# Hymba block: RMS norm, gated convolution, linear recurrence, gating, output projection

A Trainium2 kernel in Tile, and a series of changes to it. Each change is traced through the code, then its result is given.

The kernel runs a list of steps: the input projections "l", "a" and "b" for two halves of the sequence, then the output projections "o". Each float32 operand of these projections is split into a high and a low F32R part, and the tensor engine forms three products per block into PSUM; the first steps use plain 2 by 2 blocks, partly through `plain`, and most later steps use seven products of block sums held in S and T tiles. Scalar, vector and gpsimd prepare those tiles and work off each result (convolution, recurrence, sigmoid gates, norms), partly through a queue of calls that `at` fills and `tick` runs. Prepared weight sums of the first half are stored to the DRAM tiles `sd` and loaded again for the second half. Tagged pools hold the buffers: a new tile of a tag waits until an old one has had its last access, and dependencies on tiles order the engines.

## The inputs

The reference program's inputs, by name, type and shape:

~~~text
x: float32 [1, 2048, 1024]
ln_g: float32 [1024]
w_in: float32 [1024, 6144]
conv_w: float32 [3, 1024]
lru_conv_w: float32 [4, 1024]
lru_conv_b: float32 [1024]
w_a: float32 [16, 64, 64]
b_a: float32 [1024]
w_i: float32 [16, 64, 64]
b_i: float32 [1024]
lam: float32 [1024]
conv_out_g: float32 [1024]
lru_out_g: float32 [1024]
w_out: float32 [2048, 1024]
final_g: float32 [1024]
~~~

## The kernel

This version passes the check below. Parts that the changes do not touch are left out, as marked.

~~~python
from contextlib import ExitStack
import numpy as np
import concourse.bass as bass
import concourse.bacc as bacc
import concourse.tile as tile
from concourse import mybir
from concourse.bass_utils import run_bass_kernel_spmd
from concourse.masks import make_identity
from concourse._compat import with_exitstack
F32 = mybir.dt.float32
F32R = mybir.dt.float32r
AF = mybir.ActivationFunctionType
ALU = mybir.AluOpType
P = 128
D = 1024
S = 2048
C = 512
NC = S // C
NB = C // P
KT = D // P
EPS = 1e-6
PE = mybir.EngineType.PE
R = 32
NR = 3 * R
LN_G, CW, LW, LB, BA, BI, CG, LG = 0, 8, 32, 64, 72, 80, 88, 96
NPAR = 104
GB, GC, GX, GG, GLX, GLG = 0, 8, 16, 24, 32, 40
@with_exitstack
def hymba_kernel(ctx: ExitStack, tc: tile.TileContext, x, xt, w_in, par, lamc, w_gate, w_out, final_g, out):
    nc = tc.nc
    tp_ = ctx.enter_context(tc.tile_pool(name="tset", bufs=1))
    sp = ctx.enter_context(tc.tile_pool(name="sset", bufs=7))
    rawp = ctx.enter_context(tc.tile_pool(name="rawp", bufs=8))
    work = ctx.enter_context(tc.tile_pool(name="work", bufs=1))
    const = ctx.enter_context(tc.tile_pool(name="const", bufs=1))
    small = ctx.enter_context(tc.tile_pool(name="small", bufs=1))
    psu = ctx.enter_context(tc.tile_pool(name="psu", bufs=5, space=bass.MemoryType.PSUM))
    pss = ctx.enter_context(tc.tile_pool(name="pss", bufs=2, space=bass.MemoryType.PSUM))
    psn = ctx.enter_context(tc.tile_pool(name="psn", bufs=1, space=bass.MemoryType.PSUM))
    dram = ctx.enter_context(tc.tile_pool(name="dram", bufs=1, space=bass.MemoryType.DRAM))
    yd = [dram.tile([NB, P, 2 * KT, P], F32, name=f"yd{c}") for c in range(NC)]
    rsd = [dram.tile([2, NB, 3 * KT, P], F32, name=f"rsd{h}") for h in range(2)]
    rsx = [dram.tile([NB, P], F32, name=f"rsx{c}") for c in range(2)]
    xnd = [dram.tile([KT, P, C], F32, name=f"xnd{c}") for c in range(2)]
    sd = [dram.tile([7, P, 2, C], F32, name=f"sd{n}") for n in range(3 * KT)]
    so = {(ph, m): dram.tile([7, P, 2, C], F32, name=f"so{ph}{m}") for ph in range(2) for m in range(NB)}
    td = {(t, j): dram.tile([4, P, C], F32, name=f"td{t}{j}") for t in (2, 3) for j in range(NB)}
    od = [dram.tile([P, D], F32, name=f"od{b}") for b in range(S // P)]
    def wt(tag, name, n=2 * C, dt=F32, bufs=1):
        return work.tile([P, n], dt, tag=tag, bufs=bufs, name=name)
    IG, O2, HL = 2, 2, 4
    def piece(name):
        return rawp.tile([P, C], F32, tag="raw", name=name)
    def aux(name):
        return small.tile([P, C], F32, tag="aux", bufs=4, name=name)
    lam = const.tile([P, KT], F32, name="lam")
    nc.sync.dma_start(lam, lamc)
    x0 = [None] * NB + [wt(tag, "x0", bufs=n) for tag, n in (("ig", IG), ("ig", IG), ("t", 1), ("r", 1))]
    pt = const.tile([P, NPAR], F32, name="pt")
    nc.scalar.dma_start(pt, par)
    ident = const.tile([P, P], F32, name="ident")
    make_identity(nc, ident)
    eps = const.tile([P, 1], F32, name="eps")
    nc.vector.memset(eps, EPS)
    warm = const.tile([P, 1], F32, name="warm")
    nc.scalar.activation(out=warm, in_=eps, func=AF.Exp)
    sel = [const.tile([P, NR], F32R, name=f"sel{n}") for n in range(2)]
# ... lines 68 to 75 left out
    inv_hd = const.tile([NR, 1], F32, name="inv_hd")
    nc.vector.memset(inv_hd[:2 * R], 1.0 / 64)
    nc.vector.memset(inv_hd[2 * R:], 1.0 / 128)
    hx = const.tile([P, KT, 4], F32, name="hx")
    hp = const.tile([P, KT, 2], F32, name="hp")
    hl = const.tile([P, KT], F32, name="hl")
    klam = const.tile([P, KT], F32, name="klam")
    nklam = const.tile([P, KT], F32, name="nklam")
    def make_klam():
        w = [small.tile([P, KT], F32, tag=f"kl{j}", name="kl") for j in range(4)]
# ... lines 86 to 90 left out
        return lambda: klam_rest(neg, s, s2, acc)
    def klam_rest(neg, s, s2, acc):
        nc.vector.tensor_scalar(out=acc, in0=s, scalar1=2.0, scalar2=None, op0=ALU.add)
        nc.vector.reciprocal(out=acc, in_=acc)
# ... lines 95 to 111 left out
    def at(slots, *fs):
        if slots == 0:
            for f in fs:
                f()
        else:
            due.append([slots, fs])
    def tick():
# ... lines 119 to 125 left out
        if work_on[0] is not None and next(work_on[0], 0) == 0:
            work_on[0] = None
    def tt(out, a, b, op, eng=None):
        (eng or nc.vector).tensor_tensor(out=out, in0=a, in1=b, op=op)
    def low(v, hl, eng=None):
        tt(hl[1], v, hl[0].bitcast(F32), ALU.subtract, eng)
    held = [None]
    def defer(f):
        if held[0] is None:
            f()
        else:
            held[0].append(f)
    def release():
        fs, held[0] = held[0] or (), None
        for f in fs:
            f()
    def s_tile(dst, i):
        t = sp.tile([P, 2, C], F32R, tag="s", name="s")
        dst[i] = (t[:, 0, :], t[:, 1, :])
        return t
    def s_plan(n, r, dst):
        a11, a12, a21, a22 = r
        t, tiles = {}, {}
        def add(i):
            if i == 2:
                t[2] = aux("s1")
                tt(t[2], a21, a22, ALU.add)
            elif i == 1:
                t[1] = aux("s2")
                tt(t[1], t[2], a11, ALU.subtract)
            elif i == 3:
                tt(a21, a11, a21, ALU.subtract)
            else:
                tt(t[1], a12, t[1], ALU.subtract)
        def val(i):
            return {0: a11, 1: t.get(1), 2: t.get(2), 3: a21, 4: a12, 5: t.get(1), 6: a22}[i]
        def hi(i):
            tiles[i] = s_tile(dst, i)
            nc.scalar.copy(dst[i][0], val(i))
        def lo(i, eng=None):
            low(val(i), dst[i], eng)
            if PLAIN <= n < 3 * KT:
                at(3 if eng else 2, lambda: nc.sync.dma_start(sd[n][i], tiles[i].bitcast(F32)))
        g = nc.gpsimd if PLAIN + 6 < n < 3 * KT else None
        return [lambda: (add(2), add(1)),
                lambda: (hi(0), lo(0, g), add(3)),
                lambda: defer(lambda: hi(1)),
                lambda: (defer(lambda: hi(3)), lo(1)),
                lambda: (hi(2), lo(3), add(5)),
                lambda: (hi(4), lo(4, g), lo(2)),
                lambda: defer(lambda: hi(5)),
                lambda: (hi(6), lo(6, g), lo(5))]
    PLAIN = 4
    ORDER = (0, 1, 3, 2, 4, 5, 6)
    AFTER = (0, 4, 5, 1, 3, 2, 6)
    BLOCKS = (1, 3, 0, 2)
    def s_loads(src, dst, order=ORDER, at_=ORDER):
        def one(i, q):
            tile_ = s_tile(dst, i)
            nc.sync.dma_start(tile_.bitcast(F32), src[q])
        return [lambda: None] + [lambda i=i, q=q: one(i, q) for i, q in zip(order, at_)]
    home = {i: i for i in range(7)}
    def t_tile(i, j):
        hi = tp_.tile([P, C], F32R, tag=f"th{home[i]}{j}", name="th")
        lo = tp_.tile([P, C], F32R, tag=f"tl{home[i]}{j}", name="tl")
        return hi, lo
    class TPrep:
        def __init__(self, j, r, dst):
            self.j, self.r, self.dst, self.t = j, r, dst, {}
        def val(self, i):
            b11, b12, b21, b22 = (self.r.get(n) for n in range(4))
            return {0: b11, 1: self.t.get(1), 2: self.t.get(2), 3: b12, 4: b21, 5: b22,
                    6: self.t.get(1)}[i]
        def hi(self, i, v=None):
            self.dst[i, self.j] = hl = t_tile(i, self.j)
            nc.scalar.copy(hl[0], self.val(i) if v is None else v)
        def lo(self, i, eng=None, v=None):
            low(self.val(i) if v is None else v, self.dst[i, self.j], eng)
    steps = [(kind, 0, k) for k in range(KT) for kind in "lab"]
    steps += [(kind, 1, k) for kind, k in zip("lablab", (0, 1, 1, 1, 0, 0))]
    steps += [(kind, 1, k) for k in range(2, KT) for kind in "lab"]
    steps += [("o", 0, m) for m in range(KT)]
    steps += [("o", 1, m) for m in (2, 3, 4, 5, 6, 7, 0, 1)]
    X_LATE = (0, 1)
    cols = {"l": (GLX, GLG), "a": (GC, GX), "b": (GB, GG)}
    def set_of(n):
        kind, h, _ = steps[n]
        return h + (2 if kind == "o" else 0)
    def opens(n):
        return n > 0 and set_of(n) != set_of(n - 1)
    def load_z(h, m, zr, wait):
        r = [piece("raw") for _ in range(4)]
        fs = []
        for i in range(2):
# ... lines 220 to 232 left out
            for q in range(2):
# ... lines 234 to 242 left out
                fs.append(lambda zz=zz, zq=zq: tt(zz, zz, zq, ALU.mult))
        if wait is not None:
            for i in range(2):
                at(max(wait + i, 1), *fs[2 * i:2 * i + 2])
        return r, fs
    def load_s(n, d=2):
        kind, h, k = steps[n]
        if kind == "o":
            return load_z(h, k, True, d)[0]
        r = [piece("raw") for _ in range(4)]
        r[1], r[2] = r[2], r[1]
        for i in range(2):
            for q in range(2):
                nc.sync.dma_start(r[2 * i + q], w_in[cols[kind][i] + k, q])
        return r
    hlc = [0]
    def hl_tile(name, n=1):
        hlc[0] += n
        return [wt("hl", name, dt=F32R, bufs=HL) for _ in range(n)]
    def hl_done(n):
        hlc[0] -= n
    place = [0]
    made = set()
    def may():
        p = place[0]
        if 8 <= p <= 12:
            return False
        return hlc[0] < (2 if p >= 20 or p <= 2 else 4)
    def w_blocks(t, j):
        k = j + (3 - t) * KT
        return [w_out[(k + i * NB) * P:(k + i * NB + 1) * P, q * C:(q + 1) * C]
                for i in range(2) for q in range(2)]
# ... lines 275 to 346 left out
    class Change:
# ... lines 348 to 354 left out
        def slot(self, q):
            (self.of_x if self.t == 1 else self.of_w)(q)
# ... lines 357 to 363 left out
        def get(self, i, j, dst):
            b = (0, None, None, None, 2, 3, None, 1)[i]
            self.r[i, j] = dst
            nc.sync.dma_start(dst, xnd[b % 2][j + b // 2 * NB])
        def pair(self, j):
            t2 = wt("hl", "traw", bufs=HL)
            self.get(0, j, t2[:, 0:C])
            self.get(7, j, t2[:, C:2 * C])
# ... lines 372 to 378 left out
        def sixth(self):
            for j in range(NB):
                tt(self.r[6, j], self.r[6, j], self.r[1, j], ALU.subtract)
            at(1, lambda: self.cut([(6, j) for j in range(NB)]))
# ... lines 383 to 415 left out
        def place(self, i):
            for j in range(NB):
                th, tl = self.dst[i, j] = t_tile(i, j)
                self.r[i, j] = tl.bitcast(F32)
                nc.sync.dma_start(self.r[i, j], td[self.t, j][(1, 2, 3, 6).index(i)])
        def load(self, n):
            for i, j in self.order[self.loaded:n]:
# ... lines 423 to 426 left out
    def norm_rows(b):
        junk = wt("u", "junk")
        ss = small.tile([P, 1], F32, tag="ss", bufs=4, name="ss")
        rs = small.tile([P, 1], F32, tag="rs", bufs=4, name="rs")
        nc.scalar.activation(out=junk, in_=x0[b], func=AF.Square, accum_out=ss)
        nc.scalar.activation(out=rs, in_=ss, func=AF.Sqrt, scale=1.0 / D, bias=eps)
        nc.vector.reciprocal(out=rs, in_=rs)
        nc.vector.tensor_scalar(out=x0[b], in0=x0[b], scalar1=rs, scalar2=0.0, op0=ALU.mult, op1=ALU.add)
    spun = [None]
    def spin(n):
        if spun[0] is None:
            spun[0] = psn.tile([P, 2 * KT * R], F32, tag="sums", name="spin")
        for _ in range(n):
            nc.tensor.transpose(spun[0][:, 0:P], ident, ident)
    def turn(c, kt, dst, act):
        pool, tag = ((pss, "s"), (psu, "u"))[act]
        tp = pool.tile([P, C], F32, tag=tag, name="tp")
        for b in range(NB):
            nc.tensor.transpose(tp[:, b * P:(b + 1) * P], x0[c * NB + b][:, kt * P:(kt + 1) * P], ident)
        nc.scalar.activation(out=dst, in_=tp, func=AF.Copy, scale=pt[:, LN_G + kt:LN_G + kt + 1])
    def second_half():
        rs, rst = [small.tile([P, R], F32, tag=f"rs{n}", name="rs4") for n in range(2)]
        nc.vector.memset(rs, 1.0)
        def rows(c, b, ss):
            t = wt("hl", "xrow", bufs=HL)
            r0 = ((2 + c) * NB + b) * P
            nc.sync.dma_start(t, x[r0:r0 + P, :])
            at(3, lambda: nc.scalar.activation(out=t, in_=t, func=AF.Square, accum_out=ss[:, b:b + 1]))
        def root(c, ss):
            def store():
                for q in range(P // R):
                    nc.sync.dma_start(rsx[c][:, q * R:(q + 1) * R], rst[q * R:q * R + NB, :])
            nc.scalar.activation(out=rs[:, 0:NB], in_=ss, func=AF.Sqrt, scale=1.0 / D, bias=eps)
            at(1, lambda: nc.vector.reciprocal(out=rs[:, 0:NB], in_=rs[:, 0:NB]))
            at(1, lambda: nc.vector.transpose(rst, rs))
            at(3, store)
        def cols(c, kt):
            t2 = wt("hl", "xcol", bufs=HL)
            rb, t = t2[:, 0:C], t2[:, C:2 * C]
            nc.sync.dma_start(rb.rearrange("p (b q) -> p b q", b=NB),
                              rsx[c].rearrange("(o b) p -> o b p", o=1).broadcast_to((P, NB, P)))
            nc.sync.dma_start(t, xt[kt * P:(kt + 1) * P, (2 + c) * C:(3 + c) * C])
            at(3, lambda: nc.vector.scalar_tensor_tensor(
                out=t, in0=t, scalar=pt[:, LN_G + kt:LN_G + kt + 1], in1=rb,
                op0=ALU.mult, op1=ALU.mult))
            at(5, lambda: nc.sync.dma_start(xnd[c][kt], t))
        free = [21 * k + s - 1 for k in range(KT) for s in (2, 15, 17, 20) if 21 * k + s > 20]
        ss = [small.tile([P, NB], F32, tag="ss4", bufs=2, name="ss4") for _ in range(2)]
        for c in range(2):
            for b in range(NB):
                at(free.pop(0) - 7, lambda c=c, b=b: rows(c, b, ss[c]))
            at(free[0] - 6, lambda c=c: root(c, ss[c]))
        for c in range(2):
            for kt in range(KT):
                at(free.pop(1) - 7, lambda c=c, kt=kt: cols(c, kt))
    normed = [False, False]
    sums, summed = [None], [0]
    def head_norms(h):
# ... lines 485 to 490 left out
        def split():
            nc.scalar.copy(rh, sm_)
            tt(rl, sm_, rh.bitcast(F32), ALU.subtract)
        def add():
            v["ps"] = pss.tile([P, C], F32, tag="s", name="norm_ps")[:NR, 0:KT * R]
            parts = [(n, q) for n in range(2) for q in (rh, rl)]
            for m, (n, q) in enumerate(parts):
                nc.tensor.matmul(v["ps"], sel[n], q[:, (1 - n) * KT * R:(2 - n) * KT * R],
                                 start=m == 0, stop=m == 3)
        def root():
            v["rs"] = aux("hn")[:NR, 0:KT * R]
            nc.vector.transpose(v["rs"], v["ps"])
            nc.scalar.activation(out=v["rs"], in_=v["rs"], func=AF.Sqrt, scale=inv_hd, bias=eps[:NR])
        def store():
            for w in range(3):
# ... lines 506 to 517 left out
    def head_sums(h, kt, y):
        if summed[0] == 0:
            sums[0] = psn.tile([P, 2 * KT * R], F32, tag="sums", name="sums")
# ... lines 521 to 527 left out
    def finish(d0, h, kt, y, sil, gain, to=None):
        z = sil if to is None else to
        def f1():
            nc.vector.scalar_tensor_tensor(out=z, in0=y, scalar=gain, in1=sil,
                                           op0=ALU.mult, op1=ALU.mult)
        def store():
            for i in range(2):
                nc.sync.dma_start(yd[2 * h + i][:, :, kt, :].rearrange("b p t -> p b t"),
                                  z[:, i * C:(i + 1) * C].rearrange("p (b t) -> p b t", b=NB))
# ... lines 537 to 539 left out
        at(d0 + 3, lambda: head_sums(h, kt, y))
    def silu(g, late=0, eng=None):
        sg = [None]
        def f1():
            sg[0] = wt("ig", "sg", bufs=IG)
            nc.scalar.activation(out=sg[0], in_=g, func=AF.Sigmoid)
        at(2 + late, f1)
        at(4 + late, lambda: tt(g, g, sg[0], ALU.mult, eng or nc.gpsimd))
    def load_gate_w(k):
        bd = aux("bd")[:, 0:2 * P].rearrange("p (h m) -> p h m", h=2)
        bh = small.tile([P, 2, P], F32R, tag="bh", name="bh")
        bl = small.tile([P, 2, P], F32R, tag="bl", name="bl")
        nc.sync.dma_start(bd, w_gate[k])
        def part():
            nc.gpsimd.tensor_scalar(out=bh, in0=bd, scalar1=1.0, scalar2=0.0, op0=ALU.mult, op1=ALU.add)
            nc.gpsimd.tensor_tensor(out=bl, in0=bd, in1=bh.bitcast(F32), op=ALU.subtract)
        at(3, part)
        return bh, bl
    LO, HI = slice(0, 64), slice(64, P)
    N2 = 2 * C
    def lru(h, k, late=0, early=0):
# ... lines 561 to 568 left out
        def c0():
            v["u"] = wt("u", "u")
            nc.scalar.activation(out=v["u"], in_=o1[:, 1:1 + N2], func=AF.Identity, scale=lw[0],
                                 bias=pt[:, LB + k:LB + k + 1])
        def cj(j):
            nc.vector.scalar_tensor_tensor(out=v["u"], in0=o1[:, 1 + j:1 + j + N2], scalar=lw[j],
                                           in1=v["u"], op0=ALU.mult, op1=ALU.add)
        def keep():
            if h == 0:
                nc.scalar.copy(hx[:, k, :], o1[:, N2:N2 + 4])
        def sth():
            v["st"] = st = hl_tile("st", 2)
            at(6, lambda: hl_done(2))
            for j, hi in enumerate((LO, HI)):
                nc.scalar.copy(st[j][hi], v["u"][hi])
# ... lines 584 to 589 left out
        def gates(i):
# ... lines 591 to 594 left out
            for j in range(2):
                ps.append(pss.tile([P, C], F32, tag="s", name="gate"))
# ... lines 597 to 605 left out
        def s0():
            tt(v["u"], v["i"], v["u"], ALU.mult)
        def s1():
            v["T"] = wt("ig", "T", bufs=IG)
            nc.scalar.activation(out=v["T"], in_=v["r"], func=AF.Tanh, scale=nklam[:, k:k + 1])
        def s1b():
            nc.scalar.activation(out=v["r"], in_=v["r"], func=AF.Exp, scale=klam[:, k:k + 1])
        def s2():
            nc.scalar.activation(out=v["T"], in_=v["T"], func=AF.Sqrt)
        def s3():
            nc.vector.scalar_tensor_tensor(out=v["u"], in0=v["r"], scalar=1.0, in1=v["u"],
                                           op0=ALU.add, op1=ALU.mult)
        def s4():
            tt(v["u"], v["T"], v["u"], ALU.mult)
# ... lines 620 to 626 left out
        def out_():
            finish(0, h, KT + k, v["r"], g, pt[:, LG + k:LG + k + 1], v["u"] if h == 0 and k == 0 else None)
        def gw():
            v["gw"] = load_gate_w(k)
        def put(which, bank, other):
            dst = {11: o1[:, 4:4 + C], 12: o1[:, 4 + C:4 + N2], 21: g[:, 0:C], 22: g[:, C:N2]}[which]
            combine(dst, bank, other)
            if other is RAW:
                return
            if which == 12:
                at(1, c0)
                at(2, lambda: cj(1), lambda: cj(2), keep, gw)
                at(3, lambda: cj(3))
                for slots, *fs in ((5 - early, sth), (6 - early, stl), (8, lambda: gates(0)), (8, lambda: sigs(0)),
                                   (10, lambda: gates(1)), (11 - h - early, lambda: sigs(1)), (12, s1, s0),
                                   (13, s1b), (14, s2, s3), (15, s4), (16, s5), (17, out_)):
                    at(slots + late, *fs)
            if which == 21:
                silu(g, late, nc.vector if late or not h else None)
        return put
    RAW = "raw"
# ... lines 648 to 656 left out
    def conv_a(h, k):
# ... lines 658 to 664 left out
        def m1():
            tcur["t"] = wt("t", "t")
            nc.scalar.activation(out=tcur["t"], in_=p[:, 2:2 + N2], func=AF.Copy, scale=cw[0])
        def mj(j):
            nc.vector.scalar_tensor_tensor(out=tcur["t"], in0=p[:, 2 + j:2 + j + N2], scalar=cw[j],
                                           in1=tcur["t"], op0=ALU.mult, op1=ALU.add)
        def keep():
            if h == 0:
                nc.scalar.copy(hp[:, k, :], p[:, 2 + N2:4 + N2])
        def put(which, bank, other):
            if which in (11, 12):
                combine(p[:, 4:4 + C] if which == 11 else p[:, 4 + C:4 + N2], bank, other)
            else:
                if which not in xx:
                    xx[which] = aux("xx")
                combine(xx[which], bank, other)
                if other is RAW:
                    return
            if which == 12:
                at(1, lambda: tt(p[:, 4 + C:4 + N2], p[:, 4 + C:4 + N2], xx[22], ALU.mult))
            if which == 21:
                tt(p[:, 4:4 + C], p[:, 4:4 + C], xx[21], ALU.mult)
                at(1, lambda: defer(m1))
                at(2, lambda: mj(1), lambda: mj(2), keep)
        return put
    def conv_b(h, k):
        g = wt("o2", "gb", bufs=O2)
        def put(which, bank, other):
            t = tcur["t"]
            if which == 11 and other is None:
                tt(t[:, 0:C], bank, t[:, 0:C], ALU.mult)
            elif which == 11:
                tt(other, bank, other, ALU.add)
                tt(t[:, 0:C], other, t[:, 0:C], ALU.mult)
            elif which == 12 and other is None:
                tt(t[:, C:N2], bank, t[:, C:N2], ALU.mult)
            elif which == 12:
                tt(other, bank, other, ALU.add)
                tt(t[:, C:N2], other, t[:, C:N2], ALU.mult)
            else:
                combine(g[:, 0:C] if which == 21 else g[:, C:N2], bank, other)
            if which == 21:
                silu(g, 0, None if h else nc.vector)
                finish(5 if h and k == KT - 1 else 6, h, k, t, g, pt[:, CG + k:CG + k + 1])
        return put
    fg = [None]
    sm_u2, sm_q1 = [None], [None]
    def outp(ph, m):
# ... lines 713 to 717 left out
        def load(i):
            tb = 2 * m + i
            xr[i] = wt("ig", "xr", bufs=IG) if i == 0 else wt("o2", "xr", bufs=O2)
            nc.sync.dma_start(xr[i], x[tb * P:(tb + 1) * P, :] if ph == 0 else od[tb])
# ... lines 722 to 726 left out
        def rows(first, i):
            load(i)
            first.append(row(i))
# ... lines 730 to 741 left out
        def fin(i):
# ... lines 743 to 750 left out
            ss = small.tile([P, 2], F32, tag="ss", bufs=4, name="ss")
            rs = small.tile([P, 1], F32, tag="rs", bufs=4, name="rs")
            def f1():
                nc.scalar.activation(out=xr[i], in_=ob[i], func=AF.Square, accum_out=rs)
                nc.scalar.activation(out=rs, in_=rs, func=AF.Sqrt, scale=1.0 / D, bias=eps)
            def f2():
                nc.vector.reciprocal(out=rs, in_=rs)
                nc.vector.scalar_tensor_tensor(out=ob[i], in0=ob[i], scalar=rs, in1=fg[0],
                                               op0=ALU.mult, op1=ALU.mult)
            def f3():
                (nc.sync if last else nc.gpsimd).dma_start(out[tb * P:(tb + 1) * P, :], ob[i])
# ... lines 762 to 764 left out
            at(5, f3)
        def put(which, bank, other):
            i, d = which // 10 - 1, which % 10 - 1
            combine(ob[i][:, d * C:(d + 1) * C], bank, other)
            if which == 12:
                fin(0)
            if which == 21:
                fin(1)
        half = [slice(d * C, (d + 1) * C) for d in range(2)]
        sq = [small.tile([P, 4], F32, tag="sq", bufs=2, name="sq") for _ in range(2)] if last else None
        def square(i, d, n):
            nc.scalar.activation(out=xr[i][:, half[d]], in_=ob[i][:, half[d]], func=AF.Square,
                                 accum_out=sq[i][:, n:n + 1])
        def bias(i):
            nc.vector.tensor_scalar(out=sq[i][:, 1:2], in0=sq[i][:, 0:1], scalar1=1.0 / D, scalar2=EPS,
                                    op0=ALU.mult, op1=ALU.add)
        def root(i):
            rs = sq[i][:, 3:4]
            nc.scalar.activation(out=rs, in_=sq[i][:, 2:3], func=AF.Sqrt, scale=1.0 / D, bias=sq[i][:, 1:2])
            nc.vector.reciprocal(out=rs, in_=rs)
        def store(i, d, eng):
            tb = 2 * m + i
            eng.dma_start(out[tb * P:(tb + 1) * P, half[d]], ob[i][:, half[d]])
        def scaled(i, d):
            nc.vector.scalar_tensor_tensor(out=ob[i][:, half[d]], in0=ob[i][:, half[d]], scalar=sq[i][:, 3:4],
                                           in1=fg[0][:, half[d]], op0=ALU.mult, op1=ALU.mult)
            store(i, d, nc.sync)
        def put_last(which, bank, other):
# ... lines 793 to 803 left out
            elif which == 12:
                square(0, 1, 2)
                bias(0)
                root(0)
                scaled(0, 0)
            else:
                square(1, 0, 2)
                scaled(0, 1)
                root(1)
                scaled(1, 0)
                nc.scalar.activation(out=ob[1][:, half[1]], in_=ob[1][:, half[1]], func=AF.Copy,
                                     scale=sq[1][:, 3:4])
                store(1, 1, nc.scalar)
        return put_last if last else put
    def mm(bank, S_, T_, i, j, start, stop, more=False, k=None):
        sh, sl = S_[i]
        th, tl = T_[i if k is None else k, j]
        js = slice(j * P, (j + 1) * P)
        for n, (a, b) in enumerate(((sh, th), (sh, tl), (sl, th))):
            nc.tensor.matmul(bank, a[:, js], b, start=start and n == 0, stop=stop and n == 2,
                             skip_group_check=more)
    def bank(s=False):
        if s:
            return pss.tile([P, C], F32, tag="s", name="bank")
        return psu.tile([P, C], F32, tag="u", name="bank")
    def sm(tag):
        return small.tile([P, C], F32, tag=tag, name=tag)
    N = len(steps)
    T = {}
    Sn = {}
    plan = {}
    consumer = {"l": lru, "a": conv_a, "b": conv_b, "o": outp}
    redone = [n for n, (kind, h, k) in enumerate(steps) if h == 1 and kind != "o" and
              0 < 3 * k + "lab".index(kind) < PLAIN]
    def load_next(n, d=2):
        if n < N:
            Sn[n] = {}
            kind, h, k = steps[n]
            src = None
            if kind == "o":
                src = so[h, k] if (h, k) in made else None
            elif h == 1 and n not in redone:
                src = sd[3 * k + "lab".index(kind)]
            order = {}
            if opens(n):
                order = dict(order=BLOCKS, at_=range(4) if kind == "o" else BLOCKS)
            elif opens(n - 1):
                order = dict(order=AFTER, at_=AFTER)
            plan[n] = s_loads(src, Sn[n], **order) if src is not None else s_plan(n, load_s(n, d), Sn[n])
    def prep(n, s):
        if n < N:
            plan[n][s]()
    ENG = mybir.EngineType
    g = nc.gpsimd
    with tc.manual_schedule(engines={ENG.PE, ENG.Activation, ENG.DVE, ENG.Pool, ENG.SP}):
        spin(34)
        klam_late = make_klam()
        Wr = [[piece("raw") for _ in range(4)] for _ in range(2)]
        tr = [{} for _ in range(NB)]
        raw0 = [wt("hl", "traw", bufs=HL) for _ in range(NB)]
        for j in range(NB):
            for i in range(2):
                tr[j][2 * i] = raw0[j][:, i * C:(i + 1) * C]
        def get_w(m, i):
            half, q = divmod(i, 2)
            nc.sync.dma_start(Wr[m][i], w_in[cols[steps[m][0]][half] + steps[m][2], q])
        def get_x(kt):
            nc.sync.dma_start(tr[kt % NB][kt // NB * 2], xt[kt * P:(kt + 1) * P, 0:C])
        for f, *v in ((get_w, 0, 0), (get_x, 0), (get_w, 0, 2), (get_x, 1), (get_x, 2), (get_x, 3),
                      (get_w, 0, 1), (get_x, 4), (get_w, 0, 3), (get_x, 5), (get_x, 6), (get_x, 7),
# ... lines 874 to 877 left out
        xh = [[tp_.tile([P, C], F32, tag=f"{t}2{b}", name="xh") for t in ("th", "tl")] for b in range(NB)]
# ... lines 879 to 883 left out
        S0 = {}
        def s_hi(m, i, eng=None):
            if m == 1 and i == 3:
                Sp[m][i] = t_tile(1, 3)
            else:
                t = s_tile(Sp[m], i)
                if m == 0:
                    S0[i] = t
            if eng is None:
                nc.scalar.copy(Sp[m][i][0], Wr[m][i])
            else:
                eng.tensor_scalar(out=Sp[m][i][0], in0=Wr[m][i], scalar1=1.0, scalar2=None, op0=ALU.mult)
        def s_lo(m, i, eng=None):
            low(Wr[m][i], Sp[m][i], eng)
        def gain(kt):
            return pt[:, LN_G + kt:LN_G + kt + 1]
        def raw_hi(kt, eng=None):
            i, j = kt // NB * 4, kt % NB
            T[i, j] = t_tile(i, j)
            if eng is None:
                nc.scalar.activation(out=T[i, j][0], in_=tr[j][i // 2], func=AF.Copy, scale=gain(kt))
            else:
                eng.tensor_scalar(out=T[i, j][0], in0=tr[j][i // 2], scalar1=gain(kt), scalar2=None, op0=ALU.mult)
        def raw_lo(kt):
            i, j = kt // NB * 4, kt % NB
            nc.vector.scalar_tensor_tensor(out=T[i, j][1], in0=tr[j][i // 2], scalar=gain(kt),
                                           in1=T[i, j][0].bitcast(F32), op0=ALU.mult, op1=ALU.subtract)
        s_hi(0, 0, nc.vector)
        raw_hi(0, nc.vector)
        s_lo(0, 0)
        s_hi(0, 2)
        raw_lo(0)
        s_lo(0, 2)
        for kt in range(1, NB):
            raw_hi(kt)
            raw_lo(kt)
        s_hi(0, 1)
        s_lo(0, 1)
        raw_hi(4)
        raw_lo(4)
        s_hi(0, 3)
        s_lo(0, 3)
        for kt in range(NB + 1, 2 * NB):
            raw_hi(kt)
            raw_lo(kt)
        for i in (0, 2, 1, 3):
            s_hi(1, i)
            s_lo(1, i)
        klam_late()
        def products(m, cc, part, j, ts, spread=False):
            a, b = ((cc[n], Sp[m][2 * n + part]) for n in range(2))
            t = T[ts[part], j]
            order = ((a, 0, 0), (b, 0, 0), (a, 1, 0), (b, 1, 0), (a, 0, 1), (b, 0, 1)) if spread else (
                (a, 0, 0), (a, 0, 1), (a, 1, 0), (b, 0, 0), (b, 0, 1), (b, 1, 0))
            for n, ((bk, s), w, v) in enumerate(order):
                first = part == 0 and j == 0 and (n < 2 if spread else n % 3 == 0)
                last = part == 1 and j == NB - 1 and n % 3 == 2
                nc.tensor.matmul(bk, s[w][:, j * P:(j + 1) * P], t[v], start=first, stop=last,
                                 skip_group_check=True)
        raw = [[bank(), bank()] for _ in range(2)]
        for part in range(2):
            for j in range(NB):
                products(0, raw[0], part, j, (0, 4), j == 0)
        for b in range(NB, 2 * NB):
            norm_rows(b)
        lru0 = lru(0, 0)
        lru0(11, raw[0][0], RAW)
        lru0(21, raw[0][1], RAW)
        rs0, rest = [small.tile([P, NB], F32, tag="ss4", bufs=2, name="ss0") for _ in range(2)]
        def squares(b, eng=None):
            for n in range(2):
                v, acc = xh[b][n], (rs0, rest)[n][:, b:b + 1]
                if eng is None:
                    nc.scalar.activation(out=v, in_=v, func=AF.Square, accum_out=acc)
                else:
                    eng.scalar_tensor_tensor(out=v, in0=v, scalar=1.0, in1=v, op0=ALU.mult, op1=ALU.mult,
                                             accum_out=acc)
        squares(0)
        squares(1)
        squares(2, nc.vector)
        def second(j):
            for n, tag in ((1, "tl6"), (3, "th6")):
                tr[j][n] = tp_.tile([P, C], F32, tag=f"{tag}{j}", name="traw")
            for i in range(2):
                turn(1, j + i * NB, tr[j][2 * i + 1], i)
            B12 = T[3, j] = t_tile(3, j)
            nc.scalar.copy(B12[0], tr[j][1])
            Tp[j].hi(5)
            low(tr[j][1], B12)
            Tp[j].lo(5)
        for part in range(2):
            for j in range(NB):
                if part == 1 and j > 1:
                    second(j - 2)
                products(1, raw[1], part, j, (0, 4))
        squares(3)
        tt(rs0, rs0, rest, ALU.add)
        nc.scalar.activation(out=rs0, in_=rs0, func=AF.Sqrt, scale=1.0 / D, bias=eps)
        nc.vector.reciprocal(out=rs0, in_=rs0)
        conv0 = conv_a(0, 0)
        conv0(21, raw[1][1], RAW)
        def roots():
            ps = pss.tile([P, C], F32, tag="s", name="rsb")
            for b in range(NB):
                nc.tensor.transpose(ps[:, b * P:(b + 1) * P], rs0[:, b:b + 1].broadcast_to((P, P)), ident)
            rsb[0] = sm("rr")
            nc.scalar.copy(rsb[0], ps)
        def scaled(j):
            for i in (0, 4):
                v = tr[j][i // 2]
                nc.vector.scalar_tensor_tensor(out=v, in0=v, scalar=gain(j + i), in1=rsb[0],
                                               op0=ALU.mult, op1=ALU.mult)
                Tp[j].hi(i)
        def scaled_lo(j):
            for i in (0, 4):
                Tp[j].lo(i)
        Wr.append(load_s(2))
        for i in range(4):
            nc.sync.dma_start(sd[0][i], S0[i].bitcast(F32))
        c12, c22 = bank(), bank()
        for j in range(NB):
            if j + 2 < NB:
                second(j + 2)
            for cc, n in ((c12, 0), (c22, 2)):
                mm(cc, Sp[0], T, n, j, j == 0, False, k=3)
                mm(cc, Sp[0], T, n + 1, j, False, j == NB - 1, k=5)
                if j == 1 and n == 0:
                    roots()
                    lru0(11, None, rsb[0])
                    lru0(21, None, rsb[0])
            if j >= 1:
                scaled(j - 1)
        scaled(3)
        lru0(22, c22, None)
        lru0(12, c12, None)
        second_half()
        bits = []
        def bit(j):
            b11, b12, b21, b22 = (tr[j][n] for n in range(4))
            def copy(i, v):
                T[i, j] = t_tile(i, j)
                nc.scalar.copy(T[i, j][0], v)
            return [lambda: tt(b11, b12, b11, ALU.subtract),
                    lambda: (copy(2, b11), tt(b12, b22, b12, ALU.subtract)),
                    lambda: (tt(b22, b22, b11, ALU.subtract), low(b11, T[2, j])),
                    lambda: (copy(1, b22), last(j), low(b22, T[1, j]))]
        t6 = {}
        def last(j):
            t6[j] = aux("t6") if j == 3 else sm(("q1", "u2", "rr")[j])
            tt(t6[j], tr[j][2], tr[j][3], ALU.subtract)
        for j in range(NB):
            bits += bit(j)
        def do_bits(n):
            for f in bits[:n]:
                f()
            del bits[:n]
        def plain(m, order, after):
            cc = {}
            for s, which in enumerate(order):
                cc[which] = bank()
                aa, (ku, kl) = (0, 2)[which // 10 - 1], ((0, 4), (3, 5))[which % 10 - 1]
                for part in range(2):
                    tick()
                    after(2 * s + part)
                    for j in range(NB):
                        mm(cc[which], Sp[m], T, aa + part, j, part == 0 and j == 0,
                           part == 1 and j == NB - 1, k=(ku, kl)[part])
                yield which, cc[which]
        def after1(s):
            if s < 2:
                for i in (2 - 2 * s, 3 - 2 * s):
                    s_hi(2, i)
                for i in (2 - 2 * s, 3 - 2 * s):
                    s_lo(2, i)
            if s % 2 == 0:
                scaled_lo(s // 2)
            do_bits(2)
            if s == 2:
                conv0(11, raw[1][0], rsb[0])
                conv0(22, kept[22], None)
        kept = {}
        for which, b in plain(1, (22, 12), after1):
            kept[which] = b
        conv0(12, kept[12], None)
        conv0(21, None, rsb[0])
        Wr.append(load_s(3))
        def after2(s):
            if s in (0, 4):
                scaled_lo(2 + s // 4)
            if s % 2 == 0:
                s_hi(3, (2, 3, 0, 1)[s // 2])
            do_bits(1)
            if s % 2 == 0:
                s_lo(3, (2, 3, 0, 1)[s // 2])
            if s > 5:
                for j in (2 * s - 12, 2 * s - 11):
                    T[6, j] = t_tile(6, j)
                    nc.scalar.copy(T[6, j][0], t6[j])
        put = conv_b(0, 0)
        for which, b in plain(2, (22, 12, 11, 21), after2):
            put(which, b, None)
        load_next(4)
        def after3(s):
            if s in (1, 2, 3, 4, 6, 7):
                prep(4, (0, 1, 2, 3, 0, 4, 5)[s - 1])
            if s >= 6:
                js = (2 * s - 12, 2 * s - 11)
                for j in js:
                    T[3, j] = t_tile(3, j)
                    nc.scalar.copy(T[3, j][0], tr[j][1])
                for j in js:
                    low(tr[j][1], T[3, j])
                at(s - 5, lambda: [low(t6[j], T[6, j]) for j in js])
        put = lru(0, 1)
        for which, b in plain(3, (11, 12, 22, 21), after3):
            if which == 12:
                kept[0] = b
            else:
                put(which, b, None)
        put(12, kept[0], None)
        load_next(5)
        pend = None
        for n in range(PLAIN, N):
            kind, h, k = steps[n]
            S_ = Sn[n]
            last = n + 1 == N
            new = not last and set_of(n + 1) != set_of(n)
            soon = n + 2 < N and set_of(n + 2) != set_of(n + 1)
            put = lru(h, k, 2) if opens(n) and kind == "l" else consumer[kind](h, k)
            if n == 3 * KT + 6:
                work_on[0] = jobs()
            if opens(n):
                cc = {}
                for s, (which, i, t) in enumerate(((12, 1, 5), (22, 3, 5), (11, 1, 4), (21, 3, 4),
                                                   (11, 0, 0), (12, 0, 7), (22, 2, 7), (21, 2, 0))):
                    tick()
                    change.slot(8 + s)
                    if s in (0, 3, 4, 6):
                        prep(n + 1, (3, 4, 5, 6)[(0, 3, 4, 6).index(s)])
                    first = which not in cc
                    if first:
                        cc[which] = bank()
                    for j in range(NB):
                        mm(cc[which], S_, T, i, j, first and j == 0, not first and j == NB - 1, k=t)
                    if not first:
                        put(which, cc[which], None)
                    if s == 4:
                        load_next(n + 2, 4)
                continue
            late = opens(n - 1)
            bk = {}
            slots = (0, 6) + ORDER[1:] if not late else AFTER
            if kind != "o" and n > 1 and opens(n - 2):
                slots = (0, 3, 1, 6, 2, 4, 5)
            for s in range(6 if late else 8 if new or last else 7):
# ... lines 1139 to 1178 left out
                if i == 6 and not late and s < 4:
                    if pend is not None:
                        S6, B, put0, u20 = pend
                        alone = B is None
                        if alone:
                            B = bank()
# ... lines 1185 to 1220 left out
            if new:
                T = T2
# ... lines 1223 to 1226 left out
_OUT_SHAPE = (1, S, D)
def _columns(a):
    a = np.asarray(a).reshape(-1, KT, P)
    return a.transpose(2, 0, 1).reshape(P, -1)
def kernel(**inputs):
# ... lines 1232 to 1254 left out
    for name, v in host.items():
        v = np.ascontiguousarray(v)
        arrays[f"in_{name}_dram"] = v
        args.append(nc.dram_tensor(f"in_{name}_dram", v.shape, mybir.dt.from_np(v.dtype),
                                   kind="ExternalInput").ap())
    args.append(nc.dram_tensor("out_0_dram", (S, D), F32, kind="ExternalOutput").ap())
# ... lines 1261 to 1265 left out
~~~

## The check

Each version is built for the chip and then run in the instruction-level simulator with its race detector on. The run must end, and the outputs must be finite and agree with the reference within bounds. A version can fail by a data race (a PSUM bank conflict among them), a semaphore race, a deadlock, NaN or inf, wrong values, a read of memory that it has not written, or a refusal by the build. The simulator fills memory that was never written with NaN and refuses most reads of bytes that still belong to an earlier tile. Tile gives a tile its slot at its first write; tiles of one tag take their slots in the order in which the code first writes them, while other ready work may be reordered; a deadlock over slots is found when the kernel is built.

## Change 1, to the kernel above

~~~diff
--- before.py
+++ after.py
@@ -842,7 +842,7 @@
             src = None
             if kind == "o":
                 src = so[h, k] if (h, k) in made else None
-            elif h == 1 and n not in redone:
+            elif h == 1 and (k > 0 or kind == "l"):
                 src = sd[3 * k + "lab".index(kind)]
             order = {}
             if opens(n):
@@ -922,7 +922,7 @@
         raw_hi(4)
         raw_lo(4)
         s_hi(0, 3)
-        s_lo(0, 3)
+        s_lo(0, 3, g)
         for kt in range(NB + 1, 2 * NB):
             raw_hi(kt)
             raw_lo(kt)
~~~

The change makes load_next read every second-half step from sd except the "a" and "b" steps of k 0, and moves the s_lo(0, 3) subtraction to gpsimd. Two things are to be checked: whether every slice of sd that load_next reads, sd[3] included, has been written earlier, and whether the low half of Sp[0][3] is complete before the matmuls and the store to sd[0] read it.

`steps` holds ("l", 0, 1) at index 3 and ("l", 1, 1) at index 24 + 3 = 27. `redone` covers positions 1 to 3, since it asks for `0 < 3 * k + "lab".index(kind) < PLAIN` with PLAIN = 4, so it names steps 27, 28 and 29. The new test `(k > 0 or kind == "l")` still leaves out "a" and "b" of k 0, but it admits step 27, whose source becomes sd[3 * 1 + 0] = sd[3].

The stores are the loop over `sd[0][i]` and the one in `lo` under `if PLAIN <= n < 3 * KT`, whose lowest n is 4. Step 3 runs through `plain(3, ...)` on four blocks made by `s_hi(3, ...)` and `s_lo(3, ...)`, so its seven sums are not formed. `s_loads` then fetches seven slices of sd[3] that hold only the NaN fill.

`s_lo(0, 3, g)` is one gpsimd subtraction on SBUF tiles. The part 1 matmuls of `products` and the store of S0[3] read that same tile later in the code, so they wait for it. The NaN comes from sd[3] alone.

Verdict: it produces NaN or inf.

Result: the version produced NaN or inf.

~~~text
NonfiniteError: sd3_97 has 131072 nan elements, 100%
~~~

## Change 2, to the kernel above

~~~diff
--- before.py
+++ after.py
@@ -443,7 +443,11 @@
         tp = pool.tile([P, C], F32, tag=tag, name="tp")
         for b in range(NB):
             nc.tensor.transpose(tp[:, b * P:(b + 1) * P], x0[c * NB + b][:, kt * P:(kt + 1) * P], ident)
-        nc.scalar.activation(out=dst, in_=tp, func=AF.Copy, scale=pt[:, LN_G + kt:LN_G + kt + 1])
+        g = pt[:, LN_G + kt:LN_G + kt + 1]
+        if act:
+            nc.scalar.activation(out=dst, in_=tp, func=AF.Copy, scale=g)
+        else:
+            nc.vector.tensor_scalar(out=dst, in0=tp, scalar1=g, scalar2=None, op0=ALU.mult)
     def second_half():
         rs, rst = [small.tile([P, R], F32, tag=f"rs{n}", name="rs4") for n in range(2)]
         nc.vector.memset(rs, 1.0)
@@ -470,7 +474,7 @@
                 out=t, in0=t, scalar=pt[:, LN_G + kt:LN_G + kt + 1], in1=rb,
                 op0=ALU.mult, op1=ALU.mult))
             at(5, lambda: nc.sync.dma_start(xnd[c][kt], t))
-        free = [21 * k + s - 1 for k in range(KT) for s in (2, 15, 17, 20) if 21 * k + s > 20]
+        free = [21 * k + s - 2 for k in range(KT) for s in (2, 15, 17, 20) if 21 * k + s > 20]
         ss = [small.tile([P, NB], F32, tag="ss4", bufs=2, name="ss4") for _ in range(2)]
         for c in range(2):
             for b in range(NB):
@@ -949,18 +953,6 @@
         lru0 = lru(0, 0)
         lru0(11, raw[0][0], RAW)
         lru0(21, raw[0][1], RAW)
-        rs0, rest = [small.tile([P, NB], F32, tag="ss4", bufs=2, name="ss0") for _ in range(2)]
-        def squares(b, eng=None):
-            for n in range(2):
-                v, acc = xh[b][n], (rs0, rest)[n][:, b:b + 1]
-                if eng is None:
-                    nc.scalar.activation(out=v, in_=v, func=AF.Square, accum_out=acc)
-                else:
-                    eng.scalar_tensor_tensor(out=v, in0=v, scalar=1.0, in1=v, op0=ALU.mult, op1=ALU.mult,
-                                             accum_out=acc)
-        squares(0)
-        squares(1)
-        squares(2, nc.vector)
         def second(j):
             for n, tag in ((1, "tl6"), (3, "th6")):
                 tr[j][n] = tp_.tile([P, C], F32, tag=f"{tag}{j}", name="traw")
@@ -976,7 +968,11 @@
                 if part == 1 and j > 1:
                     second(j - 2)
                 products(1, raw[1], part, j, (0, 4))
-        squares(3)
+        rs0, rest = [small.tile([P, NB], F32, tag="ss4", bufs=2, name="ss0") for _ in range(2)]
+        for b in range(NB):
+            for n in range(2):
+                v, acc = xh[b][n], (rs0, rest)[n][:, b:b + 1]
+                nc.scalar.activation(out=v, in_=v, func=AF.Square, accum_out=acc)
         tt(rs0, rs0, rest, ALU.add)
         nc.scalar.activation(out=rs0, in_=rs0, func=AF.Sqrt, scale=1.0 / D, bias=eps)
         nc.vector.reciprocal(out=rs0, in_=rs0)
@@ -1004,16 +1000,22 @@
         for j in range(NB):
             if j + 2 < NB:
                 second(j + 2)
+            if j == 2:
+                roots()
+                lru0(11, None, rsb[0])
+                lru0(21, None, rsb[0])
+                scaled(0)
+                scaled(1)
+            if j == 3:
+                scaled_lo(0)
+                scaled(2)
+                scaled_lo(1)
+                scaled(3)
+                scaled_lo(2)
+                scaled_lo(3)
             for cc, n in ((c12, 0), (c22, 2)):
                 mm(cc, Sp[0], T, n, j, j == 0, False, k=3)
                 mm(cc, Sp[0], T, n + 1, j, False, j == NB - 1, k=5)
-                if j == 1 and n == 0:
-                    roots()
-                    lru0(11, None, rsb[0])
-                    lru0(21, None, rsb[0])
-            if j >= 1:
-                scaled(j - 1)
-        scaled(3)
         lru0(22, c22, None)
         lru0(12, c12, None)
         second_half()
@@ -1050,14 +1052,9 @@
                            part == 1 and j == NB - 1, k=(ku, kl)[part])
                 yield which, cc[which]
         def after1(s):
-            if s < 2:
-                for i in (2 - 2 * s, 3 - 2 * s):
-                    s_hi(2, i)
-                for i in (2 - 2 * s, 3 - 2 * s):
-                    s_lo(2, i)
-            if s % 2 == 0:
-                scaled_lo(s // 2)
+            s_hi(2, (2, 3, 0, 1)[s])
             do_bits(2)
+            s_lo(2, (2, 3, 0, 1)[s])
             if s == 2:
                 conv0(11, raw[1][0], rsb[0])
                 conv0(22, kept[22], None)
@@ -1068,8 +1065,6 @@
         conv0(21, None, rsb[0])
         Wr.append(load_s(3))
         def after2(s):
-            if s in (0, 4):
-                scaled_lo(2 + s // 4)
             if s % 2 == 0:
                 s_hi(3, (2, 3, 0, 1)[s // 2])
             do_bits(1)
@@ -1079,6 +1074,7 @@
                 for j in (2 * s - 12, 2 * s - 11):
                     T[6, j] = t_tile(6, j)
                     nc.scalar.copy(T[6, j][0], t6[j])
+                    low(t6[j], T[6, j])
         put = conv_b(0, 0)
         for which, b in plain(2, (22, 12, 11, 21), after2):
             put(which, b, None)
@@ -1093,7 +1089,6 @@
                     nc.scalar.copy(T[3, j][0], tr[j][1])
                 for j in js:
                     low(tr[j][1], T[3, j])
-                at(s - 5, lambda: [low(t6[j], T[6, j]) for j in js])
         put = lru(0, 1)
         for which, b in plain(3, (11, 12, 22, 21), after3):
             if which == 12:
~~~

The change regroups the squares, roots, scaled and scaled_lo calls, gives half of turn's evacuations to vector, lowers the free slots by one, and moves low(t6[j], T[6, j]) into after2. Two things are to be checked: whether the "hl" tiles of rows and cols get slots without a circular wait, and whether tr[j][1] has its last read before T[6, j][1] takes tag tl6{j}.

`free[0]` is now 21 + 2 - 2 = 21, so the first `rows` call is queued by `at` with 14 slots. The tiles of `raw0` in "hl" are read last in the 16 entries of `bits`, which `after1` (4 x 2) and `after2` (8 x 1) empty by the twelfth tick. `rows` asks after that, and also after the point below.

`second(0)` puts `tr[0][1]` under tag tl60, in a pool with `bufs=1`. `T[6, 0]` names its low half tl60 too. At s = 6 of `after2`, the eleventh tick, `low(t6[j], T[6, j])` is that half's first write, on vector. `tr[0][1]` is still read by `low(tr[j][1], T[3, j])` in `after3` at s = 6, eight ticks on, also on vector.

`tc.manual_schedule` lists `ENG.DVE`, so vector keeps the code's order, and the Trainium skill's TensorE page calls its queue strict FIFO. The write waits for the one slot, the slot waits for the later read, and the read stands behind the write. The circle is closed.

Verdict: it deadlocks.

Result: the version deadlocked.

~~~text
DeadlockException: Deadlock detected!
Tile p_1209 (needed by I-1270, InstMemset from kernel.py::665) is waiting for a slot of tag 'o1' of pool 'work' (bufs=1); all of that tag's slots are held by xl_1033.
Tile tl_976 (needed by I-978, InstTensorTensor from kernel.py::129) is waiting for a slot of tag 'tl60' of pool 'tset' (bufs=1); all of that tag's slots are held by traw_475.
If the tiles on a line above must be live at the same time, raise bufs= for their tag or give some of them another tag.
  line 1256, in kernel: with tile.TileContext(nc) as tc:
~~~

## Change 3, to the kernel above

~~~diff
--- before.py
+++ after.py
@@ -443,7 +443,11 @@
         tp = pool.tile([P, C], F32, tag=tag, name="tp")
         for b in range(NB):
             nc.tensor.transpose(tp[:, b * P:(b + 1) * P], x0[c * NB + b][:, kt * P:(kt + 1) * P], ident)
-        nc.scalar.activation(out=dst, in_=tp, func=AF.Copy, scale=pt[:, LN_G + kt:LN_G + kt + 1])
+        g = pt[:, LN_G + kt:LN_G + kt + 1]
+        if act:
+            nc.scalar.activation(out=dst, in_=tp, func=AF.Copy, scale=g)
+        else:
+            nc.vector.tensor_scalar(out=dst, in0=tp, scalar1=g, scalar2=None, op0=ALU.mult)
     def second_half():
         rs, rst = [small.tile([P, R], F32, tag=f"rs{n}", name="rs4") for n in range(2)]
         nc.vector.memset(rs, 1.0)
@@ -470,7 +474,7 @@
                 out=t, in0=t, scalar=pt[:, LN_G + kt:LN_G + kt + 1], in1=rb,
                 op0=ALU.mult, op1=ALU.mult))
             at(5, lambda: nc.sync.dma_start(xnd[c][kt], t))
-        free = [21 * k + s - 1 for k in range(KT) for s in (2, 15, 17, 20) if 21 * k + s > 20]
+        free = [21 * k + s + 2 for k in range(KT) for s in (2, 15, 17, 20) if 21 * k + s > 20]
         ss = [small.tile([P, NB], F32, tag="ss4", bufs=2, name="ss4") for _ in range(2)]
         for c in range(2):
             for b in range(NB):
@@ -949,18 +953,6 @@
         lru0 = lru(0, 0)
         lru0(11, raw[0][0], RAW)
         lru0(21, raw[0][1], RAW)
-        rs0, rest = [small.tile([P, NB], F32, tag="ss4", bufs=2, name="ss0") for _ in range(2)]
-        def squares(b, eng=None):
-            for n in range(2):
-                v, acc = xh[b][n], (rs0, rest)[n][:, b:b + 1]
-                if eng is None:
-                    nc.scalar.activation(out=v, in_=v, func=AF.Square, accum_out=acc)
-                else:
-                    eng.scalar_tensor_tensor(out=v, in0=v, scalar=1.0, in1=v, op0=ALU.mult, op1=ALU.mult,
-                                             accum_out=acc)
-        squares(0)
-        squares(1)
-        squares(2, nc.vector)
         def second(j):
             for n, tag in ((1, "tl6"), (3, "th6")):
                 tr[j][n] = tp_.tile([P, C], F32, tag=f"{tag}{j}", name="traw")
@@ -976,7 +968,11 @@
                 if part == 1 and j > 1:
                     second(j - 2)
                 products(1, raw[1], part, j, (0, 4))
-        squares(3)
+        rs0, rest = [small.tile([P, NB], F32, tag="ss4", bufs=2, name="ss0") for _ in range(2)]
+        for b in range(NB):
+            for n in range(2):
+                v, acc = xh[b][n], (rs0, rest)[n][:, b:b + 1]
+                nc.scalar.activation(out=v, in_=v, func=AF.Square, accum_out=acc)
         tt(rs0, rs0, rest, ALU.add)
         nc.scalar.activation(out=rs0, in_=rs0, func=AF.Sqrt, scale=1.0 / D, bias=eps)
         nc.vector.reciprocal(out=rs0, in_=rs0)
@@ -1004,16 +1000,22 @@
         for j in range(NB):
             if j + 2 < NB:
                 second(j + 2)
+            if j == 2:
+                roots()
+                lru0(11, None, rsb[0])
+                lru0(21, None, rsb[0])
+                scaled(0)
+                scaled(1)
+            if j == 3:
+                scaled_lo(0)
+                scaled(2)
+                scaled_lo(1)
+                scaled(3)
+                scaled_lo(2)
+                scaled_lo(3)
             for cc, n in ((c12, 0), (c22, 2)):
                 mm(cc, Sp[0], T, n, j, j == 0, False, k=3)
                 mm(cc, Sp[0], T, n + 1, j, False, j == NB - 1, k=5)
-                if j == 1 and n == 0:
-                    roots()
-                    lru0(11, None, rsb[0])
-                    lru0(21, None, rsb[0])
-            if j >= 1:
-                scaled(j - 1)
-        scaled(3)
         lru0(22, c22, None)
         lru0(12, c12, None)
         second_half()
@@ -1050,14 +1052,9 @@
                            part == 1 and j == NB - 1, k=(ku, kl)[part])
                 yield which, cc[which]
         def after1(s):
-            if s < 2:
-                for i in (2 - 2 * s, 3 - 2 * s):
-                    s_hi(2, i)
-                for i in (2 - 2 * s, 3 - 2 * s):
-                    s_lo(2, i)
-            if s % 2 == 0:
-                scaled_lo(s // 2)
+            s_hi(2, (2, 3, 0, 1)[s])
             do_bits(2)
+            s_lo(2, (2, 3, 0, 1)[s])
             if s == 2:
                 conv0(11, raw[1][0], rsb[0])
                 conv0(22, kept[22], None)
@@ -1068,8 +1065,6 @@
         conv0(21, None, rsb[0])
         Wr.append(load_s(3))
         def after2(s):
-            if s in (0, 4):
-                scaled_lo(2 + s // 4)
             if s % 2 == 0:
                 s_hi(3, (2, 3, 0, 1)[s // 2])
             do_bits(1)
@@ -1079,6 +1074,7 @@
                 for j in (2 * s - 12, 2 * s - 11):
                     T[6, j] = t_tile(6, j)
                     nc.scalar.copy(T[6, j][0], t6[j])
+                    low(t6[j], T[6, j])
         put = conv_b(0, 0)
         for which, b in plain(2, (22, 12, 11, 21), after2):
             put(which, b, None)
@@ -1093,7 +1089,6 @@
                     nc.scalar.copy(T[3, j][0], tr[j][1])
                 for j in js:
                     low(tr[j][1], T[3, j])
-                at(s - 5, lambda: [low(t6[j], T[6, j]) for j in js])
         put = lru(0, 1)
         for which, b in plain(3, (11, 12, 22, 21), after3):
             if which == 12:
~~~

The change regroups squares, roots, scaled and scaled_lo, gives half of turn's evacuations to vector, raises the free slots by three, and writes the low part of T[6, j] in after2. Two things are to be checked: whether every read of tr[j][1] precedes the first write of T[6, j][1] under tag tl6{j}, and whether rows and cols get "hl" slots and fill xnd before get reads it.

`second(0)` first writes `tr[0][1]` under tag tl60 of pool `tset`, which has `bufs=1`. `t_tile(6, 0)` gives the low half of `T[6, 0]` the same tag. `after2` reaches s = 6 on the eleventh tick behind `second_half()`, four ticks of step 1 plus seven of step 2, and there `low(t6[j], T[6, j])` with j = 0 makes the first write of that half, on vector.

Two reads of `tr[0][1]` come later, in `after3` at s = 6: `nc.scalar.copy(T[3, j][0], tr[j][1])` and the vector `low(tr[j][1], T[3, j])`. The block `tc.manual_schedule` includes `ENG.DVE`, so vector issues in code order. The write needs the slot, the slot needs the second `low`, and that `low` is queued behind the write: one slot, one holder, no release.

For "hl", `free[0]` is 21 + 2 + 2 = 25, so `rows` is first due at 25 - 7 = 18 ticks, and `cols` with its stores to xnd later still. All of that lies behind the eleventh tick, where vector already stands.

Verdict: it deadlocks.

Result: the version deadlocked.

~~~text
DeadlockException: Deadlock detected!
Tile p_1208 (needed by I-1270, InstMemset from kernel.py::665) is waiting for a slot of tag 'o1' of pool 'work' (bufs=1); all of that tag's slots are held by xl_1033.
Tile tl_976 (needed by I-978, InstTensorTensor from kernel.py::129) is waiting for a slot of tag 'tl60' of pool 'tset' (bufs=1); all of that tag's slots are held by traw_475.
If the tiles on a line above must be live at the same time, raise bufs= for their tag or give some of them another tag.
  line 1256, in kernel: with tile.TileContext(nc) as tc:
~~~

## Change 4, to the kernel above

~~~diff
--- before.py
+++ after.py
@@ -443,7 +443,11 @@
         tp = pool.tile([P, C], F32, tag=tag, name="tp")
         for b in range(NB):
             nc.tensor.transpose(tp[:, b * P:(b + 1) * P], x0[c * NB + b][:, kt * P:(kt + 1) * P], ident)
-        nc.scalar.activation(out=dst, in_=tp, func=AF.Copy, scale=pt[:, LN_G + kt:LN_G + kt + 1])
+        g = pt[:, LN_G + kt:LN_G + kt + 1]
+        if act:
+            nc.scalar.activation(out=dst, in_=tp, func=AF.Copy, scale=g)
+        else:
+            nc.vector.tensor_scalar(out=dst, in0=tp, scalar1=g, scalar2=None, op0=ALU.mult)
     def second_half():
         rs, rst = [small.tile([P, R], F32, tag=f"rs{n}", name="rs4") for n in range(2)]
         nc.vector.memset(rs, 1.0)
@@ -949,18 +953,6 @@
         lru0 = lru(0, 0)
         lru0(11, raw[0][0], RAW)
         lru0(21, raw[0][1], RAW)
-        rs0, rest = [small.tile([P, NB], F32, tag="ss4", bufs=2, name="ss0") for _ in range(2)]
-        def squares(b, eng=None):
-            for n in range(2):
-                v, acc = xh[b][n], (rs0, rest)[n][:, b:b + 1]
-                if eng is None:
-                    nc.scalar.activation(out=v, in_=v, func=AF.Square, accum_out=acc)
-                else:
-                    eng.scalar_tensor_tensor(out=v, in0=v, scalar=1.0, in1=v, op0=ALU.mult, op1=ALU.mult,
-                                             accum_out=acc)
-        squares(0)
-        squares(1)
-        squares(2, nc.vector)
         def second(j):
             for n, tag in ((1, "tl6"), (3, "th6")):
                 tr[j][n] = tp_.tile([P, C], F32, tag=f"{tag}{j}", name="traw")
@@ -976,7 +968,11 @@
                 if part == 1 and j > 1:
                     second(j - 2)
                 products(1, raw[1], part, j, (0, 4))
-        squares(3)
+        rs0, rest = [small.tile([P, NB], F32, tag="ss4", bufs=2, name="ss0") for _ in range(2)]
+        for b in range(NB):
+            for n in range(2):
+                v, acc = xh[b][n], (rs0, rest)[n][:, b:b + 1]
+                nc.scalar.activation(out=v, in_=v, func=AF.Square, accum_out=acc)
         tt(rs0, rs0, rest, ALU.add)
         nc.scalar.activation(out=rs0, in_=rs0, func=AF.Sqrt, scale=1.0 / D, bias=eps)
         nc.vector.reciprocal(out=rs0, in_=rs0)
@@ -1004,16 +1000,22 @@
         for j in range(NB):
             if j + 2 < NB:
                 second(j + 2)
+            if j == 2:
+                roots()
+                lru0(11, None, rsb[0])
+                lru0(21, None, rsb[0])
+                scaled(0)
+                scaled(1)
+            if j == 3:
+                scaled_lo(0)
+                scaled(2)
+                scaled_lo(1)
+                scaled(3)
+                scaled_lo(2)
+                scaled_lo(3)
             for cc, n in ((c12, 0), (c22, 2)):
                 mm(cc, Sp[0], T, n, j, j == 0, False, k=3)
                 mm(cc, Sp[0], T, n + 1, j, False, j == NB - 1, k=5)
-                if j == 1 and n == 0:
-                    roots()
-                    lru0(11, None, rsb[0])
-                    lru0(21, None, rsb[0])
-            if j >= 1:
-                scaled(j - 1)
-        scaled(3)
         lru0(22, c22, None)
         lru0(12, c12, None)
         second_half()
@@ -1050,14 +1052,9 @@
                            part == 1 and j == NB - 1, k=(ku, kl)[part])
                 yield which, cc[which]
         def after1(s):
-            if s < 2:
-                for i in (2 - 2 * s, 3 - 2 * s):
-                    s_hi(2, i)
-                for i in (2 - 2 * s, 3 - 2 * s):
-                    s_lo(2, i)
-            if s % 2 == 0:
-                scaled_lo(s // 2)
+            s_hi(2, (2, 3, 0, 1)[s])
             do_bits(2)
+            s_lo(2, (2, 3, 0, 1)[s])
             if s == 2:
                 conv0(11, raw[1][0], rsb[0])
                 conv0(22, kept[22], None)
@@ -1068,8 +1065,6 @@
         conv0(21, None, rsb[0])
         Wr.append(load_s(3))
         def after2(s):
-            if s in (0, 4):
-                scaled_lo(2 + s // 4)
             if s % 2 == 0:
                 s_hi(3, (2, 3, 0, 1)[s // 2])
             do_bits(1)
~~~

The change moves all squares behind the second product loop, gathers roots, scaled and scaled_lo at j 2 and 3, splits turn's evacuations between scalar and vector, and spreads the Sp[2] preparation. Two things are to be checked: whether rs0 and rest cover all four xh blocks before roots reads rs0, and whether products has finished with T[0, j] and T[4, j] before scaled and scaled_lo replace them.

The new loop runs `for b in range(NB)` with NB = 4 and two halves of C = 512 columns, which make up D = 1024. Its eight scalar activations write `accum_out` to column b of `rs0` for n = 0 and of `rest` for n = 1, so all four columns of both are filled. `tt(rs0, rs0, rest, ALU.add)`, the Sqrt and the reciprocal follow on `rs0`, and `roots()` at j == 2 transposes its four columns. Each link reads the tile that the one before it writes, and that dependency orders them.

`products` reads `T[0, j]` and `T[4, j]` through `ts` = (0, 4), in eight calls for step 0 and eight for step 1, all above `scaled`. `Tp[j].hi(i)` takes a new `t_tile(i, j)` under tags with one slot each, so its first write waits for those matmuls. The `mm` calls of the second loop use only `k=3` and `k=5`, so no old read stands behind `scaled`. Every `scaled_lo(j)` follows its `scaled(j)` and precedes `after1`, and `do_bits`, called there and in `after2`, is the next to overwrite `tr[j][0]`.

Verdict: it passes the check.

Result: the version passed the check.

## Change 5, on top of change 4

~~~diff
--- before.py
+++ after.py
@@ -1074,6 +1074,7 @@
                 for j in (2 * s - 12, 2 * s - 11):
                     T[6, j] = t_tile(6, j)
                     nc.scalar.copy(T[6, j][0], t6[j])
+                    low(t6[j], T[6, j])
         put = conv_b(0, 0)
         for which, b in plain(2, (22, 12, 11, 21), after2):
             put(which, b, None)
~~~

The change adds low(t6[j], T[6, j]) to after2, directly behind the scalar copy into T[6, j][0], and keeps the deferred call in after3. Two things are to be checked: whether tr[j][1], which shares tag tl6{j} with T[6, j][1], has had its last read before the added write, and whether t6[j] and T[6, j][0] still hold their values when the deferred low runs.

Tag tl60 belongs to a pool with `bufs=1`. `second(0)` writes `tr[0][1]` there, and `t_tile(6, 0)` names the low half of `T[6, 0]` with the same tag. In the version it starts from, that half is first written by the deferred call of `after3`, behind the reads of `tr[0][1]`. The added `low(t6[j], T[6, j])` writes it in `after2` at s = 6, while `low(tr[j][1], T[3, j])` stands in `after3` at s = 6, eight ticks on.

Both are vector instructions, and `tc.manual_schedule` with `ENG.DVE` keeps them in code order; the Trainium skill's TensorE page calls vector's queue strict FIFO. The added write waits for the single slot. The slot is freed only behind the later `low`. That `low` cannot issue past the added write, so neither moves.

`t6[0]` under tag q1 and `T[6, 0][0]` under th60 are both read by the deferred `low`, so their slots stay held until it ends and it would store the same difference again. Vector stops before that call is reached.

Verdict: it deadlocks.

Result: the version deadlocked.

~~~text
DeadlockException: Deadlock detected!
Tile p_1211 (needed by I-1274, InstMemset from kernel.py::665) is waiting for a slot of tag 'o1' of pool 'work' (bufs=1); all of that tag's slots are held by xl_1033.
Tile tl_976 (needed by I-978, InstTensorTensor from kernel.py::129) is waiting for a slot of tag 'tl60' of pool 'tset' (bufs=1); all of that tag's slots are held by traw_475.
If the tiles on a line above must be live at the same time, raise bufs= for their tag or give some of them another tag.
  line 1257, in kernel: with tile.TileContext(nc) as tc:
~~~
